# A change to a kernel

A Trainium2 kernel in raw Bass. Each change is traced through the code before it is run; then its result is given, and at the end why.

## The inputs

From the reference program:

~~~python
D_MODEL = 1024
BATCH = 1
SEQ = 512
DEPTH = 2
DEC_BATCH = 8
DEC_SEQ = 8
PAST_LEN = 256
PAGE_SIZE = 128
EPS = 1e-6
DN_HEADS = 4
DN_HEAD_DIM = 128
DN_WIDTH = DN_HEADS * DN_HEAD_DIM
CONV_WIDTH = 4
DN_CHUNK = 64
SWA_GROUPS = ((128, 1), (512, 4), (2048, 16))
N_SWA_GROUPS = len(SWA_GROUPS)
SWA_HEADS = 4
SWA_HEAD_DIM = 64
SWA_WIDTH = N_SWA_GROUPS * SWA_HEADS * SWA_HEAD_DIM
SWA_OUT = SWA_HEADS * SWA_HEAD_DIM
SWA_BLOCK = 128
ROPE_THETA = 10000.0
POOL_WINDOWS = (2, 4, 8, 16)
N_POOL_GROUPS = len(POOL_WINDOWS)
POOL_GROUP = 384
POOL_WIDTH = N_POOL_GROUPS * POOL_GROUP
POOL_BUF = max(POOL_WINDOWS) - 1
N_BRANCH = 3
IN_SIZES = (3 * DN_WIDTH, DN_WIDTH, DN_HEADS, DN_HEADS, 3 * SWA_WIDTH, POOL_WIDTH, N_BRANCH * D_MODEL)
IN_COLS = sum(IN_SIZES)
PEER_KEYS = 128
PEER_EXPERTS = PEER_KEYS * PEER_KEYS
PEER_HEADS = 8
PEER_TOPK = 16
PEER_DKEY = 256
PEER_BLOCK = 128
kernel_name = "hybrid_deltanet_dilated_pool_peer_step"
~~~

The reference program's inputs, by name, type and shape:

~~~text
x_prompt: float32 [1, 512, 1024]
x_sample: float32 [8, 8, 1024]
state_delta: float32 [2, 8, 4, 128, 128]
state_conv: float32 [2, 8, 3, 1536]
cache_win0: float32 [2, 8, 128, 2, 4, 64]
cache_win1: float32 [2, 8, 256, 2, 4, 64]
cache_win2: float32 [2, 8, 256, 2, 4, 64]
state_pool: float32 [2, 8, 15, 1536]
norm_mix: float32 [2, 1024]
w_in: float32 [2, 1024, 8968]
conv_w: float32 [2, 4, 1536]
a_log: float32 [2, 4]
dt_bias: float32 [2, 4]
dn_norm: float32 [2, 128]
w_pool: float32 [2, 4, 384, 384]
pool_scale: float32 [2, 1536]
w_branch: float32 [2, 2304, 1024]
w_out: float32 [2, 1024, 1024]
norm_ffn: float32 [2, 1024]
peer_query: float32 [2, 1024, 2048]
peer_subkeys: float32 [2, 2, 128, 128]
peer_up: float32 [2, 16384, 1024]
peer_down: float32 [2, 16384, 1024]
norm_final: float32 [1024]
~~~

## The kernel

This version passes the check below. Parts that the changes do not touch are left out, as marked.

~~~python
import numpy as np
from contextlib import ExitStack
import concourse.bass as bass
from concourse import mybir
F32 = mybir.dt.float32
U32 = mybir.dt.uint32
ALU = mybir.AluOpType
ACT = mybir.ActivationFunctionType
AX = mybir.AxisListType
D = 1024
DEPTH = 2
SEQ, NB, NT = 512, 8, 8
PAST = 256
# ... lines 14 to 16 left out
CONV = 4
GROUPS = ((128, 1), (512, 4), (2048, 16))
SLOTS, SD = 4, 64
SW = len(GROUPS) * SLOTS * SD
POOLS = (2, 4, 8, 16)
PG = 384
PW = len(POOLS) * PG
PBUF = max(POOLS) - 1
C_Z, C_AB, C_B = QKV, QKV + 512, QKV + 512 + 2 * H
C_U = C_B + 3 * SW
C_G = C_U + PW
IN_COLS = C_G + 3 * D
KEYS, PH, TOPK = 128, 8, 16
EXPERTS = KEYS * KEYS
NQ = PH * 2
P = 128
TILES = 5
KT = D // P
NS = NB * NT
TOK = SEQ + NS
HALF = TOK // 2
ROWS = [P, P, P, P, NS]
LEVELS = 7
_names = {}
def fresh(name):
    _names[name] = _names.get(name, 0) + 1
    return f"{name}_{_names[name]}"
def cols(n):
    return slice(n * P, n * P + ROWS[n])
# ... lines 46 to 73 left out
    for _, dil in GROUPS[1:]:
# ... lines 75 to 80 left out
    for _, dil in GROUPS[1:]:
        seg.append((PAST + t - np.arange(PAST)[None]) % dil == 0)
    for _, dil in GROUPS:
# ... lines 84 to 96 left out
class Semaphores:
    def __init__(self, make, keep):
        self.loaded = make("loaded")
        self.loaded2 = make("loaded2")
        self.loaded3 = make("loaded3")
        self.map0 = make("map0")
        self.map1 = make("map1")
# ... lines 104 to 109 stand in the diff
        self.link_pool = make("link_pool")
        self.pe_a = make("pe_a")
        self.pe_b = make("pe_b")
        self.pe_c = make("pe_c")
        self.pe_d = make("pe_d")
        self.pe_e = make("pe_e")
        self.act_a = make("act_a")
# ... lines 117 to 120 left out
        self.dve_a = make("dve_a")
        self.dve_b = make("dve_b")
        self.dve_c = make("dve_c")
# ... lines 124 to 130 left out
        self.copied = make("copied")
# ... lines 132 to 140 left out
        self.gate_in = make("gate_in")
        self.gate_exp = make("gate_exp")
        self.routed = make("routed")
        self.scored = make("scored")
        self.doubled = make("doubled")
# ... lines 146 to 151 stand in the diff
class Link:
    def __init__(self, eng, sem):
        self.eng, self.sem, self.n, self.base = eng, sem, 0, 0
    def __call__(self, ins):
        ins.then_inc(self.sem, 1)
        self.n += 1
        self.eng.wait_ge(self.sem, self.base + self.n)
def bc(ap, dim, n):
    v = ap.unsqueeze(dim)
    shape = list(v.shape)
    shape[dim] = n
    return v.broadcast_to(shape)
def table(g, name, rows=P):
    o, n = CONST[name]
    return g.consts[0:rows, o:o + n]
def ident(g, rows=P):
    return table(g, "ident", rows)[:, 0:rows]
def layer(ap, l):
    names = " ".join(f"d{i}" for i in range(len(ap.shape) - 1))
    first = names.split(" ")[0]
    return ap[bass.ds(l, 1)].rearrange(f"a {names} -> (a {first}) {names[len(first) + 1:]}")
def clear_semaphores(nc, g):
    with nc.Block() as block:
        @block.gpsimd
        def _(pool):
            for first, last in g.runs:
                pool.sem_clear(range(first, last + 1))
def norm_stage(nc, g, gamma, rows, transposed=True, ring=None, sources=()):
    s = g.s
    with ExitStack() as ctx:
        sb = lambda name, shape: ctx.enter_context(nc.sbuf_tensor(fresh(name), shape, F32))
# ... lines 183 to 185 left out
            def _(sp):
                sp.dma_start(gam[:], gamma.broadcast_to([P, D])).then_inc(s.loaded, 16)
                if sources:
                    load_ahead(sp, g, ring, sources)
# ... lines 190 to 237 left out
def project(nc, g, pe, u, weights, rhs, nk, done, free_a, free_b):
    if u >= BANKS_A:
        pe.wait_ge(free_a, u - BANKS_A + 1)
    if u >= BANKS_B:
        pe.wait_ge(free_b, 2 * (u - BANKS_B + 1))
    for k in range(nk):
        nc.tensor.matmul(part_a(g, u), weights(k), rhs(k)[:, 0:HALF], start=k == 0, stop=k == nk - 1)
        last = nc.tensor.matmul(part_b(g, u), weights(k), rhs(k)[:, HALF:TOK], start=k == 0, stop=k == nk - 1)
    last.then_inc(done, 1)
# ... lines 247 to 255 left out
    for i, src in enumerate(sources[0:2]):
        nk, w = src.shape[1], src.shape[2]
        sp.dma_start(ring[:, i, 0:nk * w].rearrange("p (k c) -> p k c", k=nk), src).then_inc(g.s.loaded3, 16)
    sp.wait_ge(g.s.loaded3, 32)
def load_slabs(sp, g, ring, sources, ahead=0):
    slab = (g.s.slab0, g.s.slab1)
    for i, src in enumerate(sources):
# ... lines 263 to 266 left out
        nk, w = src.shape[1], src.shape[2]
        sp.dma_start(ring[:, i % 2, 0:nk * w].rearrange("p (k c) -> p k c", k=nk), src).then_inc(slab[i % 2], 16)
def slab_ready(eng, g, i, ahead=0):
    if i >= ahead:
        eng.wait_ge((g.s.slab0, g.s.slab1)[i % 2], 16 * ((i - ahead) // 2 + 1))
def slab_view(ring, i, nk, w):
    return ring[:, i % 2, 0:nk * w].rearrange("p (k c) -> p k c", k=nk)
def rows_of(w):
    return w.rearrange("(k p) c -> p k c", p=P)
# ... lines 276 to 279 left out
    w_in = layer(t["w_in"], l)
    with ExitStack() as ctx:
        sb = lambda name, shape, dt=F32, c=ctx: c.enter_context(nc.sbuf_tensor(fresh(name), shape, dt))
# ... lines 283 to 286 left out
            ring = sb("ring", [P, 2, 4096], F32, inner)
# ... lines 288 to 305 left out
        def _(sp):
            load_slabs(sp, g, ring, slabs, ahead=2)
            sp.wait_ge(s.act_d, 1)
            sp.dma_start(layer(o["conv_p"], l).rearrange("b j c -> (b j) c"), new[0:3]).then_inc(s.stored, 16)
            sp.dma_start(layer(o["conv_s"], l).rearrange("b j c -> (b j) c"), new[3:27]).then_inc(s.stored, 16)
            sp.wait_ge(s.stored, 32)
            sp.wait_ge(s.loaded3, 32)
# ... lines 313 to 353 left out
        def _(pool):
            nc.gpsimd.memset(ext[:, :, 0:CONV - 1], 0.0).then_inc(s.filled, 1)
            nc.gpsimd.memset(ab[:], 0.0).then_inc(s.filled, 1)
# ... lines 357 to 447 left out
def delta_chunks(nc, g, t, o, l, zT, cc, vecs, ab, heads, gb, sb):
# ... lines 449 to 575 left out
        def _(pool):
            for i, (j, n) in enumerate(todo):
                if j > 0:
                    pool.wait_ge(s.pe_a, todo.index((j - 1, n)) + 1)
                nc.gpsimd.tensor_tensor(heads_of(lowm, n), heads_of(low, n), bc(level(n, j), 1, H), ALU.mult).then_inc(s.pool_a, 1)
# ... lines 581 to 607 left out
        def _(act):
            for i, (j, n) in enumerate(todo):
                act.wait_ge(s.pe_a, i + 1)
                if j > 0:
                    act.wait_ge(s.pe_b, todo.index((j - 1, n)) + 1)
                nc.scalar.copy(heads_of(mid, n), bank(i % 2, ROWS[n], ROWS[n])).then_inc(s.act_a, 1)
# ... lines 614 to 631 left out
    with nc.Block() as block:
# ... lines 633 to 704 left out
        def _(pool):
            for h in range(H):
                if h >= 2:
                    pool.wait_ge(s.pe_e, 2 * (h - 1))
                nc.gpsimd.tensor_tensor(kdm[:, h % 2], bc(row(krow, 4)[:, h], 1, NB), bc(table(g, "own", NS), 2, HD), ALU.mult
                                        ).then_inc(s.pool_a, 1)
# ... lines 711 to 730 left out
        def _(dve):
# ... lines 732 to 741 left out
            for u in range(2 * H):
                h, half = u // 2, u % 2
                part = st[:, h, 4 * half:4 * half + 4]
# ... lines 745 to 750 left out
    with nc.Block() as block:
        @block.scalar
        def _(act):
            nc.scalar.activation(sq, g.oa[:], ACT.Square).then_inc(s.act_a, 1)
            nc.scalar.activation(zT[:], zT[:], ACT.Silu).then_inc(s.act_b, 1)
            act.wait_ge(s.dve_a, 1)
            nc.scalar.activation(rn, rn, ACT.Sqrt).then_inc(s.act_c, 1)
        @block.tensor
        def _(pe):
            pe.wait_ge(s.act_a, 1)
            for h in range(H):
                nc.tensor.matmul(g.ps[:, h, :], g.ones[:], sq[:, h, 0:SEQ], start=True, stop=True)
                last = nc.tensor.matmul(g.ps[:, 4, h * NS:(h + 1) * NS], g.ones[:], sq[:, h, SEQ:TOK], start=True, stop=True)
            last.then_inc(s.pe_a, 1)
        @block.vector
        def _(dve):
            link = Link(dve, s.link_dve)
            dve.wait_ge(s.pe_a, 1)
            link(nc.vector.tensor_scalar(rn[:, :, 0:SEQ], g.ps[:, 0:4, :], 1.0 / HD, EPS, ALU.mult, ALU.add))
            link(nc.vector.tensor_scalar(rn[:, :, SEQ:TOK], bank(4, P, NS), 1.0 / HD, EPS, ALU.mult, ALU.add))
            nc.vector.reciprocal(rn, rn).then_inc(s.dve_a, 1)
            dve.wait_ge(s.act_b, 1)
            link(nc.vector.tensor_tensor(g.oa[:], g.oa[:], zT[:], ALU.mult))
            dve.wait_ge(s.act_c, 1)
# ... lines 775 to 798 stand in the diff
    tmp = sb("tmp", [P, 2, 4 * 24 * 32])
    half = lambda n, i: qk[0:ROWS[n], n, :].rearrange("p (h a d) -> p h a d", h=24, a=2)[:, :, i]
# ... lines 801 to 810 stand in the diff
                count += 16
            keep = min(GROUPS[i][0], PAST + NT)
            eng.dma_start(heads2(layer(o[f"win{i}_s"], l))[:, keep - NT:keep, kv], src(4)).then_inc(s.stored, 16)
            count += 16
        return 2 * count
    with nc.Block() as block:
        @block.sync
        def _(sp):
            load_slabs(sp, g, ring, [rows_of(w_in)[:, :, C_B + i * WB:C_B + (i + 1) * WB] for i in range(6)])
            sp.wait_ge(s.dve_a, 2 * TILES)
            sp.wait_ge(s.stored, store_rows(sp, 0))
        @block.gpsimd
        def _(pool):
            for i in range(3):
                src, dst = heads2(layer(t[f"cache_win{i}"], l)), heads2(layer(o[f"win{i}_s"], l))
                keep = min(GROUPS[i][0], PAST + NT)
                drop = src.shape[1] + NT - keep
                pool.dma_start(dst[:, 0:keep - NT], src[:, drop:]).then_inc(s.stored2, 16)
            for n in range(TILES):
                r = ROWS[n]
                pool.wait_ge(s.act_b, 3 * TILES + n + 1)
                if n >= 2:
# ... lines 833 to 838 stand in the diff
        def _(pe):
            for i in range(6):
                slab_ready(pe, g, i)
                w = slab_view(ring, i, KT, WB)
                for n in range(TILES):
# ... lines 844 to 850 left out
                    if i == 5:
                        pe.wait_ge(s.dve_a, 2 * n + 2)
                        for j in range(3):
# ... lines 854 to 860 left out
                            last.then_inc(s.pe_b, 1)
                if i < 5:
                    pe.wait_ge(s.pe_a, (i + 1) * TILES)
                    pe.sem_inc(s.slab_free, 1)
        @block.scalar
        def _(act):
            for i in range(6):
# ... lines 868 to 879 stand in the diff
        @block.vector
        def _(dve):
            link = Link(dve, s.link_dve)
            for n in range(TILES):
# ... lines 884 to 887 left out
                nc.vector.tensor_tensor(half(n, 0), work(n, 0), work(n, 2), ALU.subtract).then_inc(s.dve_a, 1)
# ... lines 889 to 895 stand in the diff
    units = [(n, h) for n in range(4) for h in range(SLOTS)]
    qT = lambda n, i, h: qkT[(h % 2) * SD:(h % 2 + 1) * SD, 2 * i + h // 2, cols(n)]
    kTt = lambda m0, m1, i, h: qkT[(h % 2) * SD:(h % 2 + 1) * SD, 6 + 2 * i + h // 2, m0 * P:m1 * P]
    def segments(n):
        out, at = [], 0
        for i in range(3):
            m0 = max(0, n - 1) if i == 0 else 0
            w = (n + 1 - m0) * P
            out.append((i, m0, n + 1 - m0, at, SEG[i + 1] - w))
            at += w
# ... lines 906 to 911 stand in the diff
            def scores(u):
                n, h = units[u]
                if u >= 1:
                    pe.wait_ge(s.dve_a, u)
                for i, m0, m, at, _ in segments(n)[0]:
                    last = nc.tensor.matmul(g.ps[:, i, 0:m * P], qT(n, i, h), kTt(m0, m0 + m, i, h), start=True, stop=True)
                last.then_inc(s.pe_a, 1)
# ... lines 919 to 924 stand in the diff
                        pe.wait_ge(s.act_b, quad[0] - 1)
# ... lines 926 to 928 left out
                    last.then_inc(s.pe_b, 1)
# ... lines 930 to 935 stand in the diff
                r = (h % 2) * SD
                for j, (i, m) in enumerate(tiles):
                    last = nc.tensor.matmul(g.ps[r:r + SD, 5 + u % 2, 0:P], vals[:, m, i * 256 + h * SD:i * 256 + (h + 1) * SD],
                                            pT[:, u % 2, j, :], start=j == 0, stop=j == len(tiles) - 1)
                last.then_inc(s.pe_c, 1)
# ... lines 941 to 945 left out
        def _(act):
            quad = 0
            def exps(u):
# ... lines 949 to 951 left out
                nc.scalar.activation(sc[:, u % 2, 0:w], sc[:, u % 2, 0:w], ACT.Exp, bias=stat[:, u % 2, 1:2], scale=SD ** -0.5,
                                     accum_out=stat[:, u % 2, 2:3]).then_inc(s.act_a, 1)
            exps(0)
            for u in range(len(units)):
# ... lines 956 to 961 stand in the diff
                for q in range(0, count, 4):
                    m = min(4, count - q)
                    act.wait_ge(s.pe_b, quad + 1)
# ... lines 965 to 970 stand in the diff
            def first(u):
                n, h = units[u]
                seg, w = segments(n)
                dve.wait_ge(s.pe_a, u + 1)
                if u >= 2:
                    dve.wait_ge(s.pe_c, u - 1)
# ... lines 977 to 980 left out
                last.then_inc(s.dve_a, 1)
# ... lines 982 to 1001 stand in the diff
    apart = sb("apart", [P, 6, NB, 2, NT])
# ... lines 1003 to 1014 stand in the diff
                if b >= RING:
                    sp.wait_ge(s.act_a, 3 * (b - RING + 1))
# ... lines 1017 to 1022 left out
        def _(pe):
# ... lines 1024 to 1043 left out
            def rows(h):
                if h >= 2:
                    pe.wait_ge(s.dve_b, h - 1)
                first = 5 - 2 * (h % 2)
# ... lines 1048 to 1052 left out
                last.then_inc(s.pe_c, 1)
            keys(0)
# ... lines 1055 to 1060 stand in the diff
            rows(0)
# ... lines 1062 to 1067 stand in the diff
                for j in range(5):
                    nc.tensor.transpose(g.ps[:, 0, j * NS:(j + 1) * NS], sc[:, h % 2, j * P:(j + 1) * P], ident(g, NS))
                for i in range(3):
# ... lines 1071 to 1076 stand in the diff
                r = (h % 2) * SD
# ... lines 1078 to 1084 stand in the diff
                        last = nc.tensor.matmul(g.ps[r:r + SD, 1 + h % 2, b * NT:(b + 1) * NT], vc[:, b, j, h * SD:(h + 1) * SD],
                                                pT[:, h % 2, j, b * NT:(b + 1) * NT], start=False, stop=j == 4 and b == NB - 1)
                last.then_inc(s.pe_e, 1)
        @block.scalar
        def _(act):
            for b in range(NB):
                for q in range(3):
                    act.wait_ge(s.pe_a, 3 * b + q + 1)
                    if b >= 2:
                        act.wait_ge(s.pe_b, b - 1)
# ... lines 1095 to 1100 stand in the diff
                                     accum_out=stat[:, h % 2, 2:3]).then_inc(s.act_b, 1)
            exps(0)
# ... lines 1103 to 1114 stand in the diff
            nc.vector.memset(apart[:], 0.0).then_inc(s.filled, 1)
# ... lines 1116 to 1122 stand in the diff
                                      ).then_inc(s.dve_a, 1)
            def first(h):
                dve.wait_ge(s.pe_c, h + 1)
# ... lines 1126 to 1146 left out
def pool_stage(nc, g, t, o, l, oc):
    s = g.s
    w_in = layer(t["w_in"], l)
    with ExitStack() as ctx:
        sb = lambda name, shape: ctx.enter_context(nc.sbuf_tensor(fresh(name), shape, F32))
        ring, wp = sb("ring", [P, 2, 4096]), sb("wp", [P, 2, 3, PG])
# ... lines 1153 to 1159 left out
        with nc.Block() as block:
# ... lines 1161 to 1175 left out
            def _(pool):
                for i in range(2):
                    nc.gpsimd.memset(ext[:, i, :, 0:PBUF], 0.0).then_inc(s.filled, 1)
# ... lines 1179 to 1238 left out
            def _(dve):
                link = Link(dve, s.link_dve)
                for gi, w in enumerate(POOLS):
# ... lines 1242 to 1258 left out
                    src, span = sums, 2
                    while span < w:
                        dst = spare if src is sums else sums
                        link(nc.vector.tensor_tensor(dst[:, :, 2 * span - 1:UW], src[:, :, 2 * span - 1:UW],
                                                     src[:, :, span - 1:UW - span], ALU.add))
                        src, span = dst, 2 * span
# ... lines 1265 to 1273 left out
                    for c in range(3):
# ... lines 1275 to 1277 left out
                            in1=smp(i, c)[:, :, PBUF:], op0=ALU.mult, op1=ALU.subtract)
                        if c < 2:
# ... lines 1280 to 1382 stand in the diff
        with ExitStack() as inner:
            sbi = lambda name, shape: inner.enter_context(nc.sbuf_tensor(fresh(name), shape, F32))
            keys, keysT, qT = sbi("keys", [P, 2, P]), sbi("keysT", [P, 2, P]), sbi("qT", [P, 2, TOK])
            with nc.Block() as block:
                @block.sync
                def _(sp):
                    sp.dma_start(keys[:], layer(t["peer_subkeys"], l).rearrange("s k d -> k s d")).then_inc(s.loaded, 16)
                    load_slabs(sp, g, ring, w_q, ahead=2)
# ... lines 1391 to 1442 left out
                def _(dve):
                    link = Link(dve, s.link_dve)
                    for h in range(PH):
                        dve.wait_ge(s.scored, 6 * h + 6)
                        router.head(link, 0, h)
                    router.finish(dve, link, 0, 1)
            clear_semaphores(nc, g)
class Router:
    def __init__(self, nc, g, sb, sc, ids, gates):
        self.nc, self.g, self.sc, self.ids, self.gates = nc, g, sc, ids, gates
        self.top, self.at = sb("top", [P, 2, TOPK]), sb("at", [P, 2, TOPK], U32)
        self.atf, self.best = sb("atf", [P, 2, TOPK]), sb("best", [P, PH, TOPK])
        self.pos, self.two = sb("pos", [P, TOPK], U32), sb("two", [P, 2, TOPK], U32)
        self.twof, self.num, self.den = sb("twof", [P, 2, TOPK]), sb("num", [P, PH, 2, TOPK]), sb("den", [P, 2, PH])
        self.cand, self.pick = sb("cand", [P, TOPK * TOPK]), sb("pick", [P, 2, TOPK, TOPK])
# ... lines 1458 to 1481 left out
        gt = self.gates[0:r, n, :].rearrange("p (h k) -> p h k", h=PH)
        v.tensor_tensor(gt, self.best[0:r], self.best[0:r, :, 0:1].broadcast_to([r, PH, TOPK]), ALU.subtract).then_inc(s.gate_in, 1)
        link(v.scalar_tensor_tensor(out=self.num[0:r, :, 0], in0=self.num[0:r, :, 0], scalar=float(KEYS), in1=self.num[0:r, :, 1],
                                    op0=ALU.mult, op1=ALU.add))
# ... lines 1486 to 1496 left out
CHOICES = PH * TOPK
# ... lines 1498 to 1506 left out
        sb = lambda name, shape, dt=F32: ctx.enter_context(nc.sbuf_tensor(fresh(name), shape, dt))
# ... lines 1508 to 1512 left out
            def _(sp):
                sp.dma_start(rows[NS:P, 4, :], rows[0:NS, 4, :]).then_inc(s.doubled, 16)
                sp.wait_ge(s.routed, TILES - 1)
                sp.dma_start(ids[NS:P, 4, 0:CHOICES // 2], ids[0:NS, 4, CHOICES // 2:]).then_inc(s.doubled, 16)
                sp.dma_start(gates[NS:P, 4, 0:CHOICES // 2], gates[0:NS, 4, CHOICES // 2:]).then_inc(s.doubled, 16)
# ... lines 1518 to 1611 left out
def build(nc, t, o):
    with ExitStack() as ctx:
        g = State()
        sb = lambda name, shape, dt=F32: ctx.enter_context(nc.sbuf_tensor(fresh(name), shape, dt))
        numbers = []
        def keep(name):
            return ctx.enter_context(nc.semaphore(name))
        def make(name):
            sem = keep(name)
            numbers.append(sem.num)
            return sem
        g.s = Semaphores(make, keep)
        numbers.sort()
        g.runs, first = [], numbers[0]
# ... lines 1626 to 1632 left out
        g.before = sb("before", [P, 1])
        g.ps = ctx.enter_context(nc.psum_tensor("ps", [P, 8, 512], F32))
        with nc.Block() as block:
            @block.sync
            def _(sp):
                sp.dma_start(g.consts[:], t["consts"]).then_inc(s.loaded, 16)
                sp.dma_start(g.x[:, 0:4, :], t["x_prompt"][0].rearrange("(n p) d -> p n d", p=P)).then_inc(s.loaded, 16)
                sp.dma_start(g.x[0:NS, 4, :], t["x_sample"].rearrange("b t d -> (b t) d")).then_inc(s.loaded, 16)
                sp.wait_ge(s.loaded, 48)
            @block.gpsimd
            def _(pool):
                nc.gpsimd.memset(g.ones[:], 1.0).then_inc(s.filled, 1)
                nc.gpsimd.memset(g.before[:], 0.0).then_inc(s.filled, 1)
                pool.wait_ge(s.filled, 2)
        clear_semaphores(nc, g)
        for l in range(DEPTH):
            with ExitStack() as mix:
                sbm = lambda name, shape: mix.enter_context(nc.sbuf_tensor(fresh(name), shape, F32))
# ... lines 1651 to 1657 left out
            with ExitStack() as ffn:
                sbf = lambda name, shape, dt=F32: ffn.enter_context(nc.sbuf_tensor(fresh(name), shape, dt))
                rows, ids, gates = sbf("rows", [P, TILES, D]), sbf("ids", [P, TILES, CHOICES], U32), sbf("gates", [P, TILES, CHOICES])
                sc = sbf("sc", [P, TILES - 1, NQ, KEYS])
                router = Router(nc, g, sbf, sc, ids, gates)
                with ExitStack() as inner:
                    sc0 = inner.enter_context(nc.sbuf_tensor(fresh("sc"), [P, 1, NQ, KEYS], F32))
                    router.sc0 = sc0
                    g.hT = inner.enter_context(nc.sbuf_tensor(fresh("hT"), [P, KT, TOK], F32))
                    ring = inner.enter_context(nc.sbuf_tensor(fresh("ring"), [P, 2, 4096], F32))
# ... lines 1668 to 1671 left out
        with ExitStack() as last:
            rows = last.enter_context(nc.sbuf_tensor(fresh("rows"), [P, TILES, D], F32))
# ... lines 1674 to 1676 left out
                def _(sp):
                    sp.dma_start(o["y_p"][0].rearrange("(n p) d -> p n d", p=P), rows[:, 0:4, :]).then_inc(s.stored, 16)
                    sp.dma_start(o["y_s"].rearrange("b t d -> (b t) d"), rows[0:NS, 4, :]).then_inc(s.stored, 16)
                    sp.wait_ge(s.stored, 32)
# ... lines 1681 to 1684 left out
def win(i, prompt):
    rows = min(GROUPS[i][0], SEQ if prompt else PAST + NT)
# ... lines 1687 to 1691 left out
def kernel(**inputs):
# ... lines 1693 to 1696 left out
    arrays = {f"in_{name}": np.ascontiguousarray(inputs[name]) for name in INPUTS}
    arrays["in_norm_final"] = arrays["in_norm_final"].reshape(1, D)
# ... lines 1699 to 1704 stand in the diff
    return tuple(r.results[0][f"out_{name}"] for name, _ in OUTPUTS)
~~~

## The check

Each version is built for the chip and then run in the instruction-level simulator with its race detector on. The run must end, and the outputs must be finite and agree with the reference within bounds. A version can fail by a data race, a semaphore race, a deadlock, NaN or inf, wrong values, a read of memory that it has not written, or a refusal by the build. The simulator fills memory that was never written with NaN and refuses most reads of bytes that still belong to an earlier tile.

## Change 1, to the kernel above

~~~diff
--- before.py
+++ after.py
@@ -104,6 +104,9 @@
         self.slab0 = make("slab0")
         self.slab1 = make("slab1")
         self.slab_free = make("slab_free")
+        self.gate_rows_in0 = make("gate_rows_in0")
+        self.gate_rows_in1 = make("gate_rows_in1")
+        self.gate_rows_in2 = make("gate_rows_in2")
         self.stored = make("stored")
         self.link_act = make("link_act")
         self.link_dve = make("link_dve")
@@ -146,6 +149,10 @@
         self.ab_read = make("ab_read")
         self.banks_read = make("banks_read")
         self.stored2 = keep("stored2")
+        self.gate_weights = [keep(f"gate_weights{i}") for i in range(GATE_RING)]
+        self.gate_sum = keep("gate_sum")
+        self.gate_copied = keep("gate_copied")
+        self.gate_stored = keep("gate_stored")
         self.pair = [keep(f"pair{i}") for i in range(PLACES)]
 class State:
     pass
@@ -775,24 +782,63 @@
             link(nc.vector.scalar_tensor_tensor(out=g.oa[:], in0=g.oa[:], scalar=vecs[:, 60:61], in1=rn, op0=ALU.mult, op1=ALU.mult))
             nc.vector.tensor_copy(g.pscale[:], vecs[:, 48:60]).then_inc(s.dve_b, 1)
     clear_semaphores(nc, g)
+GATE_UNITS = 3 * KT
+GATE_RING = 3
+GATE_OUT = 2
+class Gates:
+    def __init__(self, nc, g, t, l, sb):
+        self.nc, self.g, self.l = nc, g, l
+        self.w = rows_of(layer(t["w_in"], l))
+        self.rows = layer(t["gate_rows"], l)
+        self.ring, self.out = sb("gate_ring", [P, GATE_RING, KT, P]), sb("gate_out", [P, GATE_OUT, TOK])
+    def load(self, eng, i):
+        j, b = divmod(i, 3)
+        c = C_G + b * D + j * P
+        eng.dma_start(self.ring[:, i % GATE_RING], self.w[:, :, c:c + P]).then_inc(self.g.s.gate_weights[i % GATE_RING], 16)
+    def store(self, eng, i):
+        eng.wait_ge(self.g.s.gate_copied, 2 * (self.l * GATE_UNITS + i + 1))
+        eng.dma_start(self.rows[i], self.out[:, i % GATE_OUT]).then_inc(self.g.s.gate_stored, 16)
+        if i + GATE_RING < GATE_UNITS:
+            self.load(eng, i + GATE_RING)
+    def project(self, pe, v):
+        nc, g, s = self.nc, self.g, self.g.s
+        i, at = v // 2, v % 2 * HALF
+        if v % 2 == 0:
+            pe.wait_ge(s.gate_weights[i % GATE_RING], 16 * (self.l * (GATE_UNITS // GATE_RING) + i // GATE_RING + 1))
+        if self.l or v:
+            pe.wait_ge(s.gate_copied, self.l * 2 * GATE_UNITS + v)
+        for k in range(KT):
+            last = nc.tensor.matmul(g.ps[:, 7, 0:HALF], self.ring[:, i % GATE_RING, k, :], g.hT[:, k, at:at + HALF],
+                                    start=k == 0, stop=k == KT - 1)
+        last.then_inc(s.gate_sum, 1)
+    def copy(self, act, v):
+        g, s = self.g, self.g.s
+        i, at = v // 2, v % 2 * HALF
+        if v % 2 == 0 and (self.l or i >= GATE_OUT):
+            act.wait_ge(s.gate_stored, 16 * (self.l * GATE_UNITS + i - GATE_OUT + 1))
+        act.wait_ge(s.gate_sum, self.l * 2 * GATE_UNITS + v + 1)
+        self.nc.scalar.copy(self.out[:, i % GATE_OUT, at:at + HALF], g.ps[:, 7, 0:HALF]).then_inc(s.gate_copied, 1)
 def window_stage(nc, g, t, o, l):
     s = g.s
     w_in = layer(t["w_in"], l)
     with ExitStack() as ctx:
         sb = lambda name, shape, c=ctx: c.enter_context(nc.sbuf_tensor(fresh(name), shape, F32))
-        vals = sb("vals", [P, TILES, SW])
-        qkT = sb("qkT", [P, 12, TOK])
+        vals_s, qkT_s = sb("vals_s", [P, SW]), sb("qkT_s", [P, 12, NS])
+        gates = Gates(nc, g, t, l, sb)
+        with ExitStack() as prompt:
+            vals = sb("vals", [P, 4, SW], prompt)
+            qkT = sb("qkT", [P, 12, SEQ], prompt)
+            with ExitStack() as inner:
+                window_in(nc, g, t, o, l, w_in, vals, vals_s, qkT, qkT_s, gates, lambda n, sh: sb(n, sh, inner))
+            clear_semaphores(nc, g)
+            with ExitStack() as inner:
+                window_prompt(nc, g, vals, qkT, gates, lambda n, sh: sb(n, sh, inner))
+            clear_semaphores(nc, g)
         with ExitStack() as inner:
-            window_in(nc, g, t, o, l, w_in, vals, qkT, lambda n, sh: sb(n, sh, inner))
-        clear_semaphores(nc, g)
-        with ExitStack() as inner:
-            window_prompt(nc, g, vals, qkT, lambda n, sh: sb(n, sh, inner))
-        clear_semaphores(nc, g)
-        with ExitStack() as inner:
-            window_samples(nc, g, t, l, vals, qkT, lambda n, sh: sb(n, sh, inner))
+            window_samples(nc, g, t, l, vals_s, qkT_s, gates, lambda n, sh: sb(n, sh, inner))
         clear_semaphores(nc, g)
 WB = 384
-def window_in(nc, g, t, o, l, w_in, vals, qkT, sb):
+def window_in(nc, g, t, o, l, w_in, vals, vals_s, qkT, qkT_s, gates, sb):
     s = g.s
     ring = sb("ring", [P, 2, KT * WB])
     qk = sb("qk", [P, TILES, 2 * SW])
@@ -801,10 +847,12 @@
     trig = lambda name, n: bc(table(g, name, ROWS[n])[:, n * 32:(n + 1) * 32], 1, 24)
     work = lambda n, i: tmp[0:ROWS[n], n % 2, i * 768:(i + 1) * 768].rearrange("p (h d) -> p h d", h=24)
     heads2 = lambda ap: ap.rearrange("b t v h d -> b t v (h d)")
+    value = lambda n: vals[:, n] if n < 4 else vals_s[0:NS]
+    turned = lambda n: qkT[:, :, cols(n)] if n < 4 else qkT_s
     def store_rows(eng, kv):
         count = 0
         for i in range(3):
-            src = lambda n: (qk[0:ROWS[n], n, SW + i * 256:SW + (i + 1) * 256], vals[0:ROWS[n], n, i * 256:(i + 1) * 256])[kv]
+            src = lambda n: (qk[0:ROWS[n], n, SW + i * 256:SW + (i + 1) * 256], value(n)[:, i * 256:(i + 1) * 256])[kv]
             for n in range(3 if i == 0 else 0, 4):
                 at = n * P if i else 0
                 eng.dma_start(heads2(layer(o[f"win{i}_p"], l))[0, at:at + P, kv], src(n)).then_inc(s.stored, 16)
@@ -833,6 +881,8 @@
                     pool.wait_ge(s.dve_a, 2 * (n - 1))
                 nc.gpsimd.tensor_tensor(work(n, 2), half(n, 1), trig("sin", n), ALU.mult).then_inc(s.pool_a, 1)
                 nc.gpsimd.tensor_tensor(work(n, 3), half(n, 1), trig("cos", n), ALU.mult).then_inc(s.pool_a, 1)
+            for i in range(GATE_RING):
+                gates.load(pool, i)
             pool.wait_ge(s.stored2, (l + 1) * 48)
             pool.sem_inc(s.paced, 1)
         @block.tensor
@@ -868,12 +918,12 @@
                 for n in range(TILES):
                     u, r = i * TILES + n, ROWS[n]
                     act.wait_ge(s.pe_a, u + 1)
-                    dst = qk[0:r, n, i * WB:(i + 1) * WB] if i < 4 else vals[0:r, n, (i - 4) * WB:(i - 3) * WB]
+                    dst = qk[0:r, n, i * WB:(i + 1) * WB] if i < 4 else value(n)[:, (i - 4) * WB:(i - 3) * WB]
                     nc.scalar.copy(dst, g.ps[0:r, u % 4, 0:WB]).then_inc(s.act_b, 1)
                     for j in range(3 if i == 5 else 0):
                         v = 3 * n + j
                         act.wait_ge(s.pe_b, v + 1)
-                        nc.scalar.copy(qkT[:, 4 * j:4 * j + 4, cols(n)],
+                        nc.scalar.copy(turned(n)[:, 4 * j:4 * j + 4, :],
                                        g.ps[:, 4 + v % 4, :].rearrange("p (k c) -> p k c", k=4)[:, :, 0:ROWS[n]]).then_inc(s.act_c, 1)
             act.wait_ge(s.act_b, 6 * TILES)
             act.wait_ge(s.stored, store_rows(act, 1))
@@ -889,7 +939,7 @@
                 nc.vector.tensor_tensor(half(n, 1), work(n, 1), work(n, 3), ALU.add).then_inc(s.dve_a, 1)
 SEG = (0, 256, 768, 1280)
 LEN_S = (128, 256, 256)
-def window_prompt(nc, g, vals, qkT, sb):
+def window_prompt(nc, g, vals, qkT, gates, sb):
     s = g.s
     sc, pT = sb("sc", [P, 2, 1280]), sb("pT", [P, 2, 10, P])
     stat = sb("stat", [P, 2, 4])
@@ -906,6 +956,10 @@
         return out, at
     mask = table(g, "amask")
     with nc.Block() as block:
+        @block.gpsimd
+        def _(pool):
+            for i in range(len(units)):
+                gates.store(pool, i)
         @block.tensor
         def _(pe):
             quad = [0]
@@ -919,6 +973,7 @@
             def weigh(u):
                 n, h = units[u]
                 tiles = [(i, m0 + j) for i, m0, m, _, _ in segments(n)[0] for j in range(m)]
+                gates.project(pe, 2 * u)
                 pe.wait_ge(s.dve_b, u + 1)
                 for q in range(0, len(tiles), 4):
                     if quad[0] >= 2:
@@ -930,6 +985,7 @@
                     quad[0] += 1
                 if u + 2 < len(units):
                     scores(u + 2)
+                gates.project(pe, 2 * u + 1)
                 pe.wait_ge(s.act_b, quad[0])
                 if u >= 2:
                     pe.wait_ge(s.dve_c, u - 1)
@@ -956,6 +1012,7 @@
                 n, h = units[u]
                 if u + 1 < len(units):
                     exps(u + 1)
+                gates.copy(act, 2 * u)
                 count = segments(n)[1] // P
                 if u >= 2:
                     act.wait_ge(s.pe_c, u - 1)
@@ -965,6 +1022,7 @@
                     nc.scalar.copy(pT[:, u % 2, q:q + m, :], g.ps[:, 3 + quad % 2, 0:m * P].rearrange("p (k c) -> p k c", k=m)
                                    ).then_inc(s.act_b, 1)
                     quad += 1
+                gates.copy(act, 2 * u + 1)
         @block.vector
         def _(dve):
             link = Link(dve, s.link_dve)
@@ -982,20 +1040,24 @@
                 dve.wait_ge(s.dve_a, u + 1)
                 link(nc.vector.reduce_max(stat[:, u % 2, 0:1], sc[:, u % 2, 0:w], AX.X))
                 nc.vector.tensor_scalar(stat[:, u % 2, 1:2], stat[:, u % 2, 0:1], -SD ** -0.5, None, ALU.mult).then_inc(s.dve_d, 1)
+            def last(u):
+                n, h = units[u]
+                dve.wait_ge(s.pe_c, u + 1)
+                r = (h % 2) * SD
+                nc.vector.tensor_copy(g.ob[r:r + SD, h // 2, cols(n)], g.ps[r:r + SD, 5 + u % 2, 0:P]).then_inc(s.dve_c, 1)
             first(0)
             for u in range(len(units)):
-                n, h = units[u]
-                w = segments(n)[1]
+                w = segments(units[u][0])[1]
                 if u + 1 < len(units):
                     first(u + 1)
                 dve.wait_ge(s.act_a, u + 1)
                 link(nc.vector.reciprocal(stat[:, u % 2, 3:4], stat[:, u % 2, 2:3]))
                 nc.vector.tensor_scalar(sc[:, u % 2, 0:w], sc[:, u % 2, 0:w], stat[:, u % 2, 3:4], None, ALU.mult).then_inc(s.dve_b, 1)
-                dve.wait_ge(s.pe_c, u + 1)
-                r = (h % 2) * SD
-                nc.vector.tensor_copy(g.ob[r:r + SD, h // 2, cols(n)], g.ps[r:r + SD, 5 + u % 2, 0:P]).then_inc(s.dve_c, 1)
+                if u:
+                    last(u - 1)
+            last(len(units) - 1)
 RING = 4
-def window_samples(nc, g, t, l, vals, qkT, sb):
+def window_samples(nc, g, t, l, vals_s, qkT_s, gates, sb):
     s = g.s
     kc, vc = sb("kc", [P, RING, 5, 256]), sb("vc", [P, NB, 5, 256])
     kTc = sb("kTc", [P, 2, 10, P])
@@ -1003,12 +1065,18 @@
     sT = sb("sT", [P, 20, NS])
     sc, pT, stat = sb("sc", [NS, 2, 832]), sb("pT", [P, 2, 8, NS]), sb("stat", [NS, 2, 4])
     tiles = [(0, 0), (1, 0), (1, 1), (2, 0), (2, 1)]
-    q_s = lambda i, h: qkT[(h % 2) * SD:(h % 2 + 1) * SD, 2 * i + h // 2, SEQ:TOK]
-    k_s = lambda i, h: qkT[(h % 2) * SD:(h % 2 + 1) * SD, 6 + 2 * i + h // 2, SEQ:TOK]
+    q_s = lambda i, h: qkT_s[(h % 2) * SD:(h % 2 + 1) * SD, 2 * i + h // 2, :]
+    k_s = lambda i, h: qkT_s[(h % 2) * SD:(h % 2 + 1) * SD, 6 + 2 * i + h // 2, :]
     caches = [layer(t[f"cache_win{i}"], l).rearrange("b t v h d -> b t v (h d)") for i in range(3)]
     key_rows = (s.slab0, s.slab1, s.map0, s.map1)
     mask = table(g, "smask", NS)
+    done = 4 * SLOTS
     with nc.Block() as block:
+        @block.gpsimd
+        def _(pool):
+            for i in range(done, GATE_UNITS):
+                gates.store(pool, i)
+            pool.wait_ge(s.gate_stored, 16 * (l + 1) * GATE_UNITS)
         @block.sync
         def _(sp):
             for b in range(NB):
@@ -1055,6 +1123,7 @@
             for b in range(NB):
                 if b + 1 < NB:
                     keys(b + 1)
+                gates.project(pe, 2 * done + b)
                 cached_scores(b)
             pe.wait_ge(s.dve_a, NB)
             pe.wait_ge(s.act_a, 3 * NB)
@@ -1062,6 +1131,7 @@
             for h in range(SLOTS):
                 if h + 1 < SLOTS:
                     rows(h + 1)
+                gates.project(pe, 2 * done + NB + 2 * h)
                 pe.wait_ge(s.dve_d, h + 1)
                 if h:
                     pe.wait_ge(s.act_c, h)
@@ -1071,6 +1141,7 @@
                     last = nc.tensor.transpose(g.ps[0:NS, 0, (5 + i) * NS:(6 + i) * NS], sc[:, h % 2, 640 + i * NS:640 + (i + 1) * NS],
                                                ident(g, NS))
                 last.then_inc(s.pe_d, 1)
+                gates.project(pe, 2 * done + NB + 2 * h + 1)
                 pe.wait_ge(s.act_c, h + 1)
                 if h == 0:
                     pe.wait_ge(s.loaded2, 16 * 5)
@@ -1078,7 +1149,7 @@
                 if h >= 2:
                     pe.wait_ge(s.dve_c, h - 1)
                 for i in range(3):
-                    nc.tensor.matmul(g.ps[r:r + SD, 1 + h % 2, 0:NS], vals[0:NS, 4, i * 256 + h * SD:i * 256 + (h + 1) * SD],
+                    nc.tensor.matmul(g.ps[r:r + SD, 1 + h % 2, 0:NS], vals_s[0:NS, i * 256 + h * SD:i * 256 + (h + 1) * SD],
                                      pT[0:NS, h % 2, 5 + i, :], start=i == 0, stop=False)
                 for b in range(NB):
                     for j in range(5):
@@ -1095,6 +1166,9 @@
                     m = min(4, 10 - 4 * q)
                     nc.scalar.copy(kTc[:, b % 2, 4 * q:4 * q + m, :], g.ps[:, q, 0:m * P].rearrange("p (k c) -> p k c", k=m)
                                    ).then_inc(s.act_a, 1)
+                if b:
+                    gates.copy(act, 2 * done + b - 1)
+            gates.copy(act, 2 * done + NB - 1)
             def exps(h):
                 act.wait_ge(s.dve_e, h + 1)
                 nc.scalar.activation(sc[:, h % 2], sc[:, h % 2], ACT.Exp, bias=stat[:, h % 2, 1:2], scale=SD ** -0.5,
@@ -1103,12 +1177,14 @@
             for h in range(SLOTS):
                 if h + 1 < SLOTS:
                     exps(h + 1)
+                gates.copy(act, 2 * done + NB + 2 * h)
                 act.wait_ge(s.pe_d, h + 1)
                 if h >= 2:
                     act.wait_ge(s.pe_e, h - 1)
                 nc.scalar.copy(pT[:, h % 2, 0:5], g.ps[:, 0, 0:5 * NS].rearrange("p (k c) -> p k c", k=5)).then_inc(s.link_act, 1)
                 nc.scalar.copy(pT[0:NS, h % 2, 5:8], g.ps[0:NS, 0, 5 * NS:8 * NS].rearrange("p (k c) -> p k c", k=3)
                                ).then_inc(s.act_c, 1)
+                gates.copy(act, 2 * done + NB + 2 * h + 1)
         @block.vector
         def _(dve):
             link = Link(dve, s.link_dve)
@@ -1116,7 +1192,7 @@
             dve.wait_ge(s.filled, 1)
             for a in range(2):
                 rows = slice(a * SD, (a + 1) * SD)
-                nc.vector.tensor_copy(apart[rows, :, :, a], qkT[rows, 0:6, SEQ:TOK].rearrange("p c (b t) -> p c b t", b=NB)).then_inc(s.copied, 1)
+                nc.vector.tensor_copy(apart[rows, :, :, a], qkT_s[rows, 0:6, :].rearrange("p c (b t) -> p c b t", b=NB)).then_inc(s.copied, 1)
             for b in range(NB):
                 dve.wait_ge(s.pe_b, b + 1)
                 nc.vector.tensor_copy(sT[:, :, b * NT:(b + 1) * NT], g.ps[:, 3 + b % 2, 0:20 * NT].rearrange("p (e c) -> p e c", e=20)
@@ -1280,103 +1356,81 @@
                             link(last)
                     last.then_inc(s.dve_c, 1)
     clear_semaphores(nc, g)
+BRANCHES = ((4, 0), (2, 4), (12, 6))
+MERGE_RING = 3
 def merge_stage(nc, g, t, l, oc):
     s = g.s
-    w_in, w_b, w_o = rows_of(layer(t["w_in"], l)), rows_of(layer(t["w_branch"], l)), rows_of(layer(t["w_out"], l))
-    NW = 3 * KT + 18
-    src = [(g.oa, 4, 0), (g.ob, 2, 4), (oc, 12, 6)]
+    w_b, w_o, logits = rows_of(layer(t["w_branch"], l)), rows_of(layer(t["w_out"], l)), layer(t["gate_rows"], l)
+    src = (g.oa, g.ob, oc)
     with ExitStack() as ctx:
         sb = lambda name, shape: ctx.enter_context(nc.sbuf_tensor(fresh(name), shape, F32))
-        merged = sb("merged", [P, KT, TOK])
-        with ExitStack() as inner:
-            sbi = lambda name, shape: inner.enter_context(nc.sbuf_tensor(fresh(name), shape, F32))
-            ring = sbi("ring", [P, 2, NW * P])
-            gate, term = sbi("gate", [P, 2, TOK]), sbi("term", [P, TOK])
-            view = lambda j: ring[:, j % 2].rearrange("p (k c) -> p k c", k=NW)
-            slab, first = (s.slab0, s.slab1), (s.map0, s.map1)
-            units = [(j, b) for j in range(KT) for b in range(3)]
-            with nc.Block() as block:
-                @block.sync
-                def _(sp):
-                    for j in range(KT):
-                        if j >= 2:
-                            sp.wait_ge(s.pe_b, 3 * (j - 1))
-                        for b in range(3):
-                            c = C_G + b * D + j * P
-                            sp.dma_start(view(j)[:, b * KT:(b + 1) * KT], w_in[:, :, c:c + P]).then_inc((first if b == 0 else slab)[j % 2], 16)
-                            if b == 0:
-                                sp.dma_start(view(j)[:, 3 * KT:], w_b[:, :, j * P:(j + 1) * P]).then_inc(slab[j % 2], 16)
-                @block.tensor
-                def _(pe):
-                    for u, (j, b) in enumerate(units):
-                        if b == 0:
-                            pe.wait_ge(first[j % 2], 16 * (j // 2 + 1))
-                        w = view(j)
-                        if u >= 2:
-                            pe.wait_ge(s.act_a, 2 * (u - 1))
-                        for k in range(KT):
-                            nc.tensor.matmul(g.ps[:, u % 2, 0:HALF], w[:, b * KT + k, :], g.hT[:, k, 0:HALF], start=k == 0, stop=k == KT - 1)
-                            last = nc.tensor.matmul(g.ps[:, 4 + u % 2, 0:HALF], w[:, b * KT + k, :], g.hT[:, k, HALF:TOK],
-                                                    start=k == 0, stop=k == KT - 1)
-                        last.then_inc(s.pe_a, 1)
-                        if b == 0:
-                            pe.wait_ge(slab[j % 2], 48 * (j // 2 + 1))
-                        if u >= 2:
-                            pe.wait_ge(s.dve_a, u - 1)
-                        out, nk, k0 = src[b]
-                        for k in range(nk):
-                            nc.tensor.matmul(g.ps[:, 2 + u % 2, 0:HALF], w[:, 3 * KT + k0 + k, :], out[:, k, 0:HALF], start=k == 0, stop=k == nk - 1)
-                            last = nc.tensor.matmul(g.ps[:, 6 + u % 2, 0:HALF], w[:, 3 * KT + k0 + k, :], out[:, k, HALF:TOK],
-                                                    start=k == 0, stop=k == nk - 1)
-                        last.then_inc(s.pe_b, 1)
-                @block.scalar
-                def _(act):
-                    for u, (j, b) in enumerate(units):
-                        act.wait_ge(s.pe_a, u + 1)
-                        if u >= 2:
-                            act.wait_ge(s.dve_a, u - 1)
-                        nc.scalar.activation(gate[:, u % 2, 0:HALF], g.ps[:, u % 2, 0:HALF], ACT.Sigmoid).then_inc(s.act_a, 1)
-                        nc.scalar.activation(gate[:, u % 2, HALF:TOK], g.ps[:, 4 + u % 2, 0:HALF], ACT.Sigmoid).then_inc(s.act_a, 1)
-                @block.vector
-                def _(dve):
-                    link = Link(dve, s.link_dve)
-                    for u, (j, b) in enumerate(units):
-                        dve.wait_ge(s.act_a, 2 * u + 2)
-                        dve.wait_ge(s.pe_b, u + 1)
-                        to = merged[:, j, :] if b == 0 else term[:]
-                        nc.vector.tensor_tensor(to[:, 0:HALF], gate[:, u % 2, 0:HALF], g.ps[:, 2 + u % 2, 0:HALF], ALU.mult).then_inc(s.link_dve, 1)
-                        link.n += 1
-                        nc.vector.tensor_tensor(to[:, HALF:TOK], gate[:, u % 2, HALF:TOK], g.ps[:, 6 + u % 2, 0:HALF], ALU.mult).then_inc(s.dve_a, 1)
-                        dve.wait_ge(s.dve_a, u + 1)
-                        if b:
-                            link(nc.vector.tensor_tensor(merged[:, j, :], merged[:, j, :], term[:], ALU.add))
-            clear_semaphores(nc, g)
-        with ExitStack() as inner:
-            ring = inner.enter_context(nc.sbuf_tensor(fresh("ring"), [P, 2, 4096], F32))
-            with nc.Block() as block:
-                @block.sync
-                def _(sp):
-                    load_slabs(sp, g, ring, [w_o[:, :, i * 512:(i + 1) * 512] for i in range(2)])
-                @block.tensor
-                def _(pe):
-                    for i in range(2):
-                        slab_ready(pe, g, i)
-                        w = slab_view(ring, i, KT, 512)
-                        for n in range(TILES):
-                            u = i * TILES + n
-                            if u >= 4:
-                                pe.wait_ge(s.dve_a, u - 3)
-                            for k in range(KT):
-                                last = nc.tensor.matmul(g.ps[0:ROWS[n], u % 4, :], merged[:, k, cols(n)], w[:, k, :], start=k == 0, stop=k == KT - 1)
-                            last.then_inc(s.pe_a, 1)
-                @block.vector
-                def _(dve):
-                    for u in range(2 * TILES):
-                        i, n = u // TILES, u % TILES
-                        part = g.x[0:ROWS[n], n, i * 512:(i + 1) * 512]
-                        dve.wait_ge(s.pe_a, u + 1)
-                        nc.vector.tensor_tensor(part, part, g.ps[0:ROWS[n], u % 4, :], ALU.add).then_inc(s.dve_a, 1)
-            clear_semaphores(nc, g)
+        merged, w_out = sb("merged", [P, KT, TOK]), sb("w_out", [P, KT, D])
+        ring, gate = sb("ring", [P, MERGE_RING, 18, P]), sb("gate", [P, MERGE_RING, 3, TOK])
+        term = sb("term", [P, TOK])
+        units = [(j, b) for j in range(KT) for b in range(3)]
+        weights, gate_in = (s.slab0, s.slab1, s.map0), (s.gate_rows_in0, s.gate_rows_in1, s.gate_rows_in2)
+        with nc.Block() as block:
+            @block.sync
+            def _(sp):
+                for j in range(KT):
+                    r = j % MERGE_RING
+                    if j >= MERGE_RING:
+                        sp.wait_ge(s.pe_a, 3 * (j - MERGE_RING + 1))
+                    sp.dma_start(ring[:, r], w_b[:, :, j * P:(j + 1) * P]).then_inc(weights[r], 16)
+                    if j >= MERGE_RING:
+                        sp.wait_ge(s.dve_a, 3 * (j - MERGE_RING + 1))
+                    sp.dma_start(gate[:, r], logits[3 * j:3 * j + 3].rearrange("b p c -> p b c")).then_inc(gate_in[r], 16)
+                    if j == MERGE_RING - 1:
+                        sp.dma_start(w_out[:], w_o).then_inc(s.loaded, 16)
+            @block.tensor
+            def _(pe):
+                for u, (j, b) in enumerate(units):
+                    if b == 0:
+                        pe.wait_ge(weights[j % MERGE_RING], 16 * (j // MERGE_RING + 1))
+                    if u >= 2:
+                        pe.wait_ge(s.dve_a, u - 1)
+                    nk, k0 = BRANCHES[b]
+                    for k in range(nk):
+                        w = ring[:, j % MERGE_RING, k0 + k, :]
+                        nc.tensor.matmul(g.ps[:, u % 2, 0:HALF], w, src[b][:, k, 0:HALF], start=k == 0, stop=k == nk - 1)
+                        last = nc.tensor.matmul(g.ps[:, 2 + u % 2, 0:HALF], w, src[b][:, k, HALF:TOK], start=k == 0, stop=k == nk - 1)
+                    last.then_inc(s.pe_a, 1)
+                pe.wait_ge(s.loaded, 16)
+                pe.wait_ge(s.dve_b, KT)
+                for u in range(2 * TILES):
+                    i, n = u // TILES, u % TILES
+                    if u >= 4:
+                        pe.wait_ge(s.dve_c, u - 3)
+                    for k in range(KT):
+                        last = nc.tensor.matmul(g.ps[0:ROWS[n], 4 + u % 4, :], merged[:, k, cols(n)], w_out[:, k, i * 512:(i + 1) * 512],
+                                                start=k == 0, stop=k == KT - 1)
+                    last.then_inc(s.pe_b, 1)
+            @block.scalar
+            def _(act):
+                for j in range(KT):
+                    act.wait_ge(gate_in[j % MERGE_RING], 16 * (j // MERGE_RING + 1))
+                    nc.scalar.activation(gate[:, j % MERGE_RING], gate[:, j % MERGE_RING], ACT.Sigmoid).then_inc(s.act_a, 1)
+            @block.vector
+            def _(dve):
+                link = Link(dve, s.link_dve)
+                for u, (j, b) in enumerate(units):
+                    dve.wait_ge(s.act_a, j + 1)
+                    dve.wait_ge(s.pe_a, u + 1)
+                    to, gt = (merged[:, j, :] if b == 0 else term[:]), gate[:, j % MERGE_RING, b]
+                    nc.vector.tensor_tensor(to[:, 0:HALF], gt[:, 0:HALF], g.ps[:, u % 2, 0:HALF], ALU.mult).then_inc(s.link_dve, 1)
+                    link.n += 1
+                    nc.vector.tensor_tensor(to[:, HALF:TOK], gt[:, HALF:TOK], g.ps[:, 2 + u % 2, 0:HALF], ALU.mult).then_inc(s.dve_a, 1)
+                    dve.wait_ge(s.dve_a, u + 1)
+                    if b:
+                        link(nc.vector.tensor_tensor(merged[:, j, :], merged[:, j, :], term[:], ALU.add))
+                    if b == 2:
+                        dve.sem_inc(s.dve_b, 1)
+                for u in range(2 * TILES):
+                    i, n = u // TILES, u % TILES
+                    part = g.x[0:ROWS[n], n, i * 512:(i + 1) * 512]
+                    dve.wait_ge(s.pe_b, u + 1)
+                    nc.vector.tensor_tensor(part, part, g.ps[0:ROWS[n], 4 + u % 4, :], ALU.add).then_inc(s.dve_c, 1)
+        clear_semaphores(nc, g)
 def score_stage(nc, g, t, l, sc, router, ring, w_q):
     s = g.s
     with ExitStack() as ctx:
@@ -1699,6 +1753,7 @@
     arrays["in_peer"] = np.concatenate([arrays.pop(f"in_{name}") for name in TABLES], axis=2)
     arrays["in_consts"] = constants()
     t = {name[3:]: nc.dram_tensor(name, a.shape, mybir.dt.from_np(a.dtype), kind="ExternalInput").ap() for name, a in arrays.items()}
+    t["gate_rows"] = nc.dram_tensor("gate_rows", (DEPTH, GATE_UNITS, P, TOK), F32, kind="Internal").ap()
     o = {name: nc.dram_tensor(f"out_{name}", shape, F32, kind="ExternalOutput").ap() for name, shape in OUTPUTS}
     build(nc, t, o)
     r = run(nc, [arrays], core_ids=[0])
~~~

### Trace

1. Hunks in order.
- Semaphores: `gate_rows_in0..2` by `make`; `gate_weights[0..2]`, `gate_sum`, `gate_copied`, `gate_stored` by `keep`, so never cleared.
- `Gates`: `gate_ring` [P,3,8,128], `gate_out` [P,2,576], PSUM bank 7, DRAM `gate_rows`; methods load, store, project, copy.
- `window_stage`: vals/qkT split into prompt and sample tensors.
- `window_in`: `value`, `turned`; three weight loads from pool.
- `window_prompt`: pool stores 0..15, PE projects, ACT copies, DVE `last` moved one unit later.
- `window_samples`: units 16..23, reads moved to `vals_s`, `qkT_s`.
- `merge_stage`: rewritten; gates come from DRAM; banks 0-3 and 4-7.
- `kernel`: internal DRAM tensor (2, 24, 128, 576).

2. Names and shapes. `value(4)` is `vals_s[0:NS]`, [64,768]; `turned(4)` is `qkT_s`, [P,12,64], matching the copy of `0:ROWS[n]` = 64 columns. ACT writes both for n=4, and the samples stage reads `vals_s[0:NS, ...]` and `qkT_s[..., :]`. These are the same bytes, kept in the outer context. Unit i = 3j+b through `divmod(i, 3)`, and merge reads `logits[3 * j:3 * j + 3]`. The mapping agrees.

3. Space. `window_in` now holds 3072+3072+12288+4608+12288+24576+24576+30720+24576 = 139776 bytes per partition, about 17 KiB more than before. The table and persistent sizes are partly left out, so no total can be formed.

4. Is bank 7 free? In `window_prompt`, scores use `g.ps[:, i, ...]` for 0-2, transposes 3-4, outputs 5-6. In samples, keys use q = 0..2, cached scores 3-4, and the row scores start at `first = 5 - 2 * (h % 2)`; the exact row matmuls are left out, but 832 columns from bank 5 end in bank 6. `HALF` = 288 fp32 fits one bank. ACT and PE alternate on bank 7: project v waits `gate_copied` >= 48l+v, and copy v waits `gate_sum` >= 48l+v+1. For v=0 at l=0 no wait is needed; v=1 waits 1; v=47 waits 47. That order is closed on both sides.

5. Weight ring. Project of unit 0 waits `gate_weights[0]` >= 16; unit 3 waits 32; at l=1 unit 0 waits 16*(8+0+1) = 144, and layer 0 gave 8*16 = 128. Load i+3 is issued in `store(i)` after `gate_copied` >= 2(24l+i+1), so both projections of unit i have been copied, hence finished reading the slot. Load i was itself waited for by project i, so a slot's semaphore never has two DMAs in flight. Unit 16's weights were loaded by store 13 in the previous block; the ring and semaphore outlive it.

6. Does the moved DVE tail deadlock? Weigh(0): project 0 first, then `dve_b` >= 1. DVE runs first(0), first(1), then waits `act_a` 1, which `exps(0)` gives before ACT needs `gate_sum`. Middle u=5: weigh(5) waits `dve_c` >= 4, given by last(3), which DVE ran in iteration 4 after `dve_b(4)`. first(6) waits `pe_c` >= 5, weigh(4), which needs only `dve_b` 5, ACT's quads and copies of unit 4. Project 11 stands after scores(7), which needs `dve_a` >= 7 from first(6). ACT's copy 11 comes after the quads of unit 5, so it does not hold them. The last unit ends with `last(15)`. No cycle appears. Output bank 5+u%2 is reused only after `dve_c` >= u-1, covering unit u-2.

7. Samples order. PE at b does keys(b+1), project(32+b), cached_scores(b); project(32+b) needs copy 31+b, which ACT issues at the end of its iteration b, after keys(b) only. The tail copy 39 precedes `exps(0)`; project 40 waits 40. In the h loop PE does project 40+2h, transposes, project 41+2h, then waits `act_c`; ACT copies in the same order. This terminates at v=47.

8. The output ring. `store(i)` waits `gate_copied` >= 2(24l+i+1), then does `eng.dma_start(self.rows[i], self.out[:, i % GATE_OUT]).then_inc(self.g.s.gate_stored, 16)`. It never waits on `gate_stored`. `copy` for unit i >= 2 does `act.wait_ge(s.gate_stored, 16 * (self.l * GATE_UNITS + i - GATE_OUT + 1))` before overwriting `out[:, i % 2]`. First trip, l=0, i=2, v=4: the wait is for 16, meant to say store 0 has finished reading slot 0. Which increments can be there? ACT has already issued copies 0..3, so `gate_copied` can be 4 and pool can have issued store 1 as well. Is store 1 held until store 0 lands? Store 1 needs copies 2 and 3; unit 1 has no `gate_stored` wait since i < 2 at l=0. Between the two stores pool only issues load 3. So stores 0 and 1 can be in flight together on one semaphore.

9. Could queue order rescue it? The Trainium skill's DMA page says the increment of 16 is one per SDMA engine, that the engines finish independently, and that two in-flight DMAs sharing a semaphore let a wait for the earlier pass on the later one's engine completions. So 16 may be, say, 10 of store 0 and 6 of store 1, and ACT then overwrites slot 0 while store 0 still reads it. Same-queue issue is no cover: that page says nothing orders DMAs across the engines.

10. Middle trip, i=10: wait for 144, stores 0..8. Copy of unit 9 waited for 128, so stores up to 7 are settled; stores 8 and 9 may both be open. The same ambiguity recurs. The last one, i=23, waits 16*22 with stores 21 and 22 open. Only the final `pool.wait_ge(s.gate_stored, 16 * (l + 1) * GATE_UNITS)` is a total and unambiguous, so merge reads finished rows.

11. Does timing close it? Unit work lies between, so store 0 usually ends before store 1 is issued, and the data would usually be right. No wait makes that an order. Elsewhere the code gives each slot its own semaphore: `slab0`/`slab1`, `gate_weights[i % GATE_RING]`, `gate_in[r]`.

12. Merge. `weights[r]` at j=3 waits 32, and sp issued that load after `pe_a` >= 3, so one load is open per slot. Gate reload waits `dve_a` >= 3(j-2), after the multiplies of that slot; ACT's sigmoid preceded them through `act_a`. DVE's first-half multiply signals `link_dve` only, but precedes the signalling half on a strict FIFO engine. PE's second part waits `loaded` 16 and `dve_b` 8; each `dve_b` increment follows a waited `link`. Banks 0-3 and 4-7 are disjoint, and `u >= 4` waits `dve_c`. The removed inner clear is matched by fresh semaphores (`pe_b`, `dve_b`, `dve_c`). Nothing fails here.

13. Weighing. Banks, weights, deadlock and merge show no fault on the printed waits. The open point is `gate_stored`: an intermediate threshold on a semaphore that two unordered stores increment, first at unit 2 of layer 0. The data overwrite of `gate_out` is its consequence, so the semaphore race is met first. The forecast is a semaphore race, with some doubt left for a detector that orders DMAs of one queue.

Verdict before the run: it fails with a semaphore race (chance of passing: 30 in 100).

### Result

The version failed with a semaphore race.

~~~text
SemaphoreRace: Activation (I-4058) waits for semaphore $158 gate_stored >= 16, which can be met by Pool (I-3328) (incremented it to 16) and also by Pool (I-3331) (incremented it to 32): on hardware the wait may pass after either.
~~~

## Trying a fix

Step 8 found this: Activation's wait I-4058 for `gate_stored` >= 16 is `copy` at unit 2, layer 0; Pool's I-3328 and I-3331 are stores 0 and 1. A repair must give each `gate_out` slot its own count, covering step 10's later waits too.

~~~diff
--- before.py
+++ after.py
@@ -153,5 +153,5 @@
         self.gate_sum = keep("gate_sum")
         self.gate_copied = keep("gate_copied")
-        self.gate_stored = keep("gate_stored")
+        self.gate_stored = [keep(f"gate_stored{i}") for i in range(GATE_OUT)]
         self.pair = [keep(f"pair{i}") for i in range(PLACES)]
 class State:
@@ -798,5 +798,5 @@
     def store(self, eng, i):
         eng.wait_ge(self.g.s.gate_copied, 2 * (self.l * GATE_UNITS + i + 1))
-        eng.dma_start(self.rows[i], self.out[:, i % GATE_OUT]).then_inc(self.g.s.gate_stored, 16)
+        eng.dma_start(self.rows[i], self.out[:, i % GATE_OUT]).then_inc(self.g.s.gate_stored[i % GATE_OUT], 16)
         if i + GATE_RING < GATE_UNITS:
             self.load(eng, i + GATE_RING)
@@ -816,5 +816,5 @@
         i, at = v // 2, v % 2 * HALF
         if v % 2 == 0 and (self.l or i >= GATE_OUT):
-            act.wait_ge(s.gate_stored, 16 * (self.l * GATE_UNITS + i - GATE_OUT + 1))
+            act.wait_ge(s.gate_stored[i % GATE_OUT], 16 * (self.l * (GATE_UNITS // GATE_OUT) + i // GATE_OUT))
         act.wait_ge(s.gate_sum, self.l * 2 * GATE_UNITS + v + 1)
         self.nc.scalar.copy(self.out[:, i % GATE_OUT, at:at + HALF], g.ps[:, 7, 0:HALF]).then_inc(s.gate_copied, 1)
@@ -1077,5 +1077,6 @@
             for i in range(done, GATE_UNITS):
                 gates.store(pool, i)
-            pool.wait_ge(s.gate_stored, 16 * (l + 1) * GATE_UNITS)
+            for i in range(GATE_OUT):
+                pool.wait_ge(s.gate_stored[i], 16 * (l + 1) * (GATE_UNITS // GATE_OUT))
         @block.sync
         def _(sp):
~~~

Store i+2 needs the copies of unit i+2, which follow ACT's wait for store i, so one store per slot is open. Unit 2 waits 16; layer 1's units 0 and 1 wait 192, exactly layer 0's twelve stores per slot. The final waits reach 192 and 384. One more semaphore is taken, probably within the 256 on the core, of which some are reserved. A second fault hidden by the first, perhaps in the left-out lines or the rewritten merge, is the main remaining risk. Chance of passing: 85 in 100.

The patched version passed the check.

The check confirms that the patch cures the fault; the patched version was not run on a chip. The stores of the two slots can still be in flight together. The cost is one more semaphore. The try's "must" is too strong: a wait by Pool for each store before it issues the next would also order the increments, though the two stores could then not be in flight together (not run). The run tested all four hunks together. The split final wait follows from the list; its old total was sound.

## Why change 1 failed

Where DMAs make the increments, a wait below the total that is not already met by increments known to have landed is safe only if each increment that it does not count is ordered after the wait, or after the increments that it counts. Store 1's was ordered after neither, and by the Trainium skill's DMA page the engines of the two stores finish independently. Before the change the gates stayed in SBUF, so no such stores existed.

The output on hardware could be wrong too: mixed increments can let ACT overwrite `gate_out` slot 0 while store 0 still reads it (not run).

The trace in hindsight. Step 8 decided it, with step 9 giving the rule.

Step 10 is false in "Copy of unit 9 waited for 128, so stores up to 7 are settled". Copy 18 can meet 128 while stores 7 and 8 are both open, so a mix of their increments may satisfy it and store 7 need not have finished. Its "Only the final" is too narrow as well: layer 1's waits at units 0 and 1, for 368 and 384, come after layer 0's final wait, when all 24 stores of that layer have landed.

Two further uses of "only" are too narrow. In step 6, weigh(4) also waits for the weights of unit 4, for copy 7 of unit 3, for `dve_c` >= 3 and, inside scores(6), for `dve_a` >= 6. In step 7, ACT's iteration b also waits for `pe_b` >= b - 1 from b = 2 on, and for b = 0 copy 31 was already issued in `window_prompt`. None of these waits closes a cycle.

Step 4's row-score banks and step 3's space total rest partly on left-out lines. The patched version, which alters only `gate_stored`, settles for the check the doubts on space, bank 7, deadlock and the merge. The failing run's message settles step 13's doubt whether the detector orders DMAs of one queue: it did not take these two Pool stores as ordered.

To carry over. When a wait is for fewer increments than its semaphore will receive, check that each increment it does not count is ordered after the wait, or after the increments that it counts. For a ring of slots, one semaphore per slot instead of one per stream gives this where each slot's next DMA is issued only after the wait for its last one; waiting for each DMA before the next is issued gives it too.
